# A change to a kernel

A Trainium2 kernel in Tile for eight cores. Each change is traced through the code before it is run; then its result is given, and at the end why.

## The inputs

From the reference program:

~~~python
D_MODEL = 1024
BATCH = 1
SEQ = 256
DEPTH = 2
N_MIXERS = 4
D_FF = 2816
N_MOD = 9
EPS = 1e-6
Q_BLOCK = 128
GRID_W = 64
POOL_WINDOWS = (2, 4, 8, 16)
N_POOL = len(POOL_WINDOWS)
POOL_GROUP = D_MODEL // N_POOL
DIFF_HEADS = 8
DIFF_HEAD_DIM = D_MODEL // DIFF_HEADS // 2
DIFF_V_DIM = 2 * DIFF_HEAD_DIM
ROPE_THETA = 500000.0
ROT_DIM = DIFF_HEAD_DIM // 4
GQA_HEADS = 8
GQA_KV_HEADS = 2
GQA_HEAD_DIM = D_MODEL // GQA_HEADS
GQA_GROUP = GQA_HEADS // GQA_KV_HEADS
GQA_Q_DIM = GQA_HEADS * GQA_HEAD_DIM
GQA_KV_DIM = GQA_KV_HEADS * GQA_HEAD_DIM
AXIAL_THETA = 10000.0
AXIAL_DIM = GQA_HEAD_DIM // 2
CONV_WIDTH = 3
kernel_name = "hybrid_interleaved_adaln_encoder"
_drawn_inputs = setup_float32
def setup_float32(seed: int = 0) -> dict:
    key = jax.random.key(0)
    ks = jax.random.split(key, 24)
    def nrm(k, shape, scale):
        return jax.random.normal(k, shape, jnp.float32) * scale
    D = D_MODEL
    return {
        "x": nrm(ks[0], (BATCH, SEQ, D), 1.0),
        "c": nrm(ks[1], (BATCH, D), 1.0),
        "mod_w": nrm(ks[2], (DEPTH, D, N_MOD * D), 0.5 * D ** -0.5),
        "mod_b": nrm(ks[3], (DEPTH, N_MOD * D), 0.02),
        "norm_g": 1.0 + nrm(ks[4], (DEPTH, 3, D), 0.1),
        "ffn_w_gu": nrm(ks[5], (DEPTH, 2, D, 2 * D_FF), D ** -0.5),
        "ffn_w_down": nrm(ks[6], (DEPTH, 2, D_FF, D), D_FF ** -0.5),
        "pool_w": nrm(ks[7], (N_POOL, POOL_GROUP, POOL_GROUP), POOL_GROUP ** -0.5),
        "pool_scale": 1.0 + nrm(ks[8], (D,), 0.1),
        "diff_w_qkv": nrm(ks[9], (D, 3 * D), D ** -0.5),
        "diff_lambda": nrm(ks[10], (4, DIFF_HEAD_DIM), 0.1),
        "diff_subln_g": 1.0 + nrm(ks[11], (DIFF_V_DIM,), 0.1),
        "diff_w_o": nrm(ks[12], (D, D), D ** -0.5),
        "gqa_w_qkv": nrm(ks[13], (D, GQA_Q_DIM + 2 * GQA_KV_DIM), D ** -0.5),
        "gqa_q_norm_g": 1.0 + nrm(ks[14], (GQA_HEAD_DIM,), 0.1),
        "gqa_k_norm_g": 1.0 + nrm(ks[15], (GQA_HEAD_DIM,), 0.1),
        "gqa_w_o": nrm(ks[16], (D, D), D ** -0.5),
        "conv_w_in": nrm(ks[17], (D, 3 * D), D ** -0.5),
        "conv_w": nrm(ks[18], (CONV_WIDTH, D), CONV_WIDTH ** -0.5),
        "conv_w_out": nrm(ks[19], (D, D), D ** -0.5),
        "final_g": 1.0 + nrm(ks[20], (D,), 0.1),
    }
def setup_float32(seed=0):
    import zlib
    import numpy as np
    out = dict(_drawn_inputs(seed))
    spreads = {}
    factors = {'diff_lambda': 2.956, 'diff_subln_g': 2.836}
    for name, (base, spread) in spreads.items():
        noise = np.random.default_rng([zlib.crc32(name.encode()), seed]).standard_normal(out[name].shape)
        drawn = base * np.exp(spread * noise) if base else spread * noise
        out[name] = __import__('jax').numpy.asarray(drawn.astype(out[name].dtype))
    for name, factor in factors.items():
        out[name] = (out[name] * factor).astype(out[name].dtype)
    return out
def setup_inputs():
    return {k: jnp.asarray(v).astype(jnp.bfloat16) for k, v in setup_float32(0).items()}
~~~

## The kernel

This version passes the check below. Parts that the changes do not touch are left out, as marked.

~~~python
import math
import ml_dtypes
import numpy as np
import concourse.bass as bass
from concourse import mybir
F32 = mybir.dt.float32
BF = mybir.dt.bfloat16
I32 = mybir.dt.int32
ACTF = mybir.ActivationFunctionType
OP = mybir.AluOpType
AX = mybir.AxisListType
CORES = ("core_a", "core_b", "hbm")
EPS = 1e-6
# ... lines 14 to 20 left out
        "diff_w_o": (CORES, None),
    }
def _tables():
    ident = np.eye(128, dtype=np.float32)
    rot = np.zeros((128, 128), np.float32)
    for b in (0, 64):
        for d in range(8):
# ... lines 28 to 34 stand in the diff
    sn = np.zeros((128, 256), np.float32)
    for b in (0, 64):
        for h in (0, 8):
            cs[b + h:b + h + 8] = np.cos(ang)
            sn[b + h:b + h + 8] = np.sin(ang)
    rope = np.concatenate([cs, sn], axis=1)
    pool = np.zeros((8, 2, 96), np.float32)
    for r in range(8):
        for s in range(2):
            t = 128 * s + 16 * r + np.arange(16)
            for g, w in enumerate((2, 4, 8, 16)):
                cnt = np.clip(t + w // 2, 0, 256) - np.clip(t - w // 2, 0, 256)
                pool[r, s, g * 16:(g + 1) * 16] = 1.0 / cnt
            tw = 128 * s + 16 * r - 8 + np.arange(32)
            pool[r, s, 64:96] = (tw >= 0) & (tw < 256)
# ... lines 50 to 55 stand in the diff
    cb_np, rope_np, pool_np = _tables()
    cb_d = nc.inline_tensor(cb_np, name="cb_tab")
    rope_d = nc.inline_tensor(rope_np, name="rope_tab")
    pool_d = nc.inline_tensor(pool_np, name="pool_tab")
    pid_s = nc.sync.partition_id()
    pid_v = nc.vector.partition_id()
    with (
        tc.sbuf_pool(name="wt", bufs=1) as W,
        tc.sbuf_pool(name="wk", bufs=2) as K,
        tc.psum_pool(name="ps", bufs=3) as PS,
    ):
        def wt(shape, dt, name, tag=None):
            return W.tile(shape, dt, name=name, tag=tag or name)
        def ps_gu(shape=(128, 512), dt=F32):
            return PS.tile(list(shape), dt, name="gu", tag="gu", bufs=3)
        def ps_y(shape=(128, 512), dt=F32):
            return PS.tile(list(shape), dt, name="yp", tag="yp", bufs=3)
        def ps_r(shape=(128, 512), dt=F32):
            return PS.tile(list(shape), dt, name="rd", tag="rd", bufs=2)
        x_sb = wt([128, 2, 1024], BF, "x_sb", "wg11")
        xn = wt([128, 2, 1024], BF, "xn", "wu11")
        xTp = wt([128, 8, 272], BF, "xTp", "wd11")
# ... lines 78 to 84 stand in the diff
        subg = wt([128, 1], BF, "subg")
        MP = ((0, 16), (16, 32), (48, 24))
        modw = [[None] * 3, [None] * 3]
        wg = [[None, None], [None, None]]
        wu = [[None, None], [None, None]]
        wd = [[None, None], [None, None]]
        late = {}
        def q_mod(l, i):
            b, n = MP[i]
            modw[l][i] = t = wt([128, n * 128], BF, f"modw{l}{i}", f"modw{i}")
            h = n * 64 if n > 16 else n * 128
            for k in range(0, n * 128, h):
                yield h * 128 * 2 / 3.3e5, t[:, k:k + h], ins["mod_w"][l][:, b * 128 + k:b * 128 + k + h]
        def q_gu(l, j, which):
            src = ins["ffn_w_gu"][l][j].rearrange("(c p) f -> p c f", p=128)
            t = (wg, wu)[which]
            t[l][j] = wt([128, 8, FF], BF, f"w{which}{l}{j}", f"w{'gu'[which]}{l}{j}")
            for k in range(0, 8, 4):
                yield 1.1, t[l][j][:, k:k + 4, :], src[:, k:k + 4, bass.ds(pid_s * FF + 2816 * which, FF)]
        def q_d(l, j):
            src = ins["ffn_w_down"][l][j]
# ... lines 106 to 111 stand in the diff
        def q_qkv():
            qsrc = ins["diff_w_qkv"].rearrange("(c p) f -> p c f", p=128)
            late["wqkv"] = t = wt([128, 8, 3, 128], BF, "wqkv")
            for i in range(3):
                yield 1.46, t[:, :, i, :], qsrc[:, :, bass.ds(pid_s * 128 + 1024 * i, 128)]
        def q_att():
            late["rope"] = t = wt([128, 512], F32, "rope")
            yield 0.8, t[:], rope_d[:, :]
            late["wo"] = t = wt([128, 1024], BF, "wo")
            yield 0.8, t[:], ins["diff_w_o"][:, :]
        def stream(*gens):
            for key, g in gens:
                for item in g:
                    yield key, item
                done.add(key)
        done = set()
        def pull(gen, budget=1e9, until=None, gate=None):
            while budget > 0 and (until is None or until not in done):
                got = next(gen, None)
                if got is None:
                    break
                _, (cost, o, i) = got
                ld = nc.sync.dma_start(out=o, in_=i)
                budget -= cost
                if gate is not None:
# ... lines 137 to 163 stand in the diff
        rs_out = [[wt([128, 8, 8, rs_w[i]], BF, f"rs{i}{s}") for s in range(2)] for i in range(5)]
        ag_out = [[wt([128, 8, 8, 16], BF, f"ag{i}{s}") for s in range(2)] for i in range(4)]
        fin_out = [wt([128, 1024], BF, f"fo{s}") for s in range(2)]
        shared = [t[:] for t in fin_out] + [t[:] for a in rs_out + ag_out + m_out for t in a]
# ... lines 168 to 198 stand in the diff
                n = MP[i][1]
                p = ps_r()
# ... lines 201 to 208 stand in the diff
                v.tensor_reduce(out=mod[l][:, b0:b0 + n], in_=m_out[l][i][:].rearrange("p r b -> p b r"),
                                axis=AX.X, op=OP.add)
                src = pt[l][:, b0:b0 + n]
                v.tensor_tensor(out=mod[l][:, b0:b0 + n], in0=mod[l][:, b0:b0 + n], in1=src, op=OP.add)
                for f, k in ((make_A, 0),) if i == 0 else ((make_G, 0), (make_A, 1), (make_G, 1)) if i == 1 else ((make_A, 2), (make_G, 2)):
                    f(l, k)
            v.memset(xTp[:, :, 0:8], 0.0)
            v.memset(xTp[:, :, 264:272], 0.0)
            v.memset(h0[:, :, 0:8], 0.0)
# ... lines 218 to 242 stand in the diff
            def blk(l, j):
                return mod[l][:, 8 * j:8 * j + 8]
            A = [[wt([128, 8], F32, f"A{l}{n}") for n in range(3)] for l in range(2)]
            B = [[blk(l, 3 * n) for n in range(3)] for l in range(2)]
            Gt = [[wt([128, 8], F32, f"G{l}{n}") for n in range(3)] for l in range(2)]
            def make_A(l, n):
                v.scalar_tensor_tensor(out=A[l][n][:], in0=blk(l, 3 * n + 1), scalar=1.0, in1=gT[l][n],
                                       op0=OP.add, op1=OP.mult)
            def make_G(l, n):
                g = blk(l, 3 * n + 2)
                if n == 1 and l == 0:
                    v.tensor_tensor(out=Gt[l][n][:], in0=g, in1=pscale, op=OP.mult)
                else:
                    v.tensor_scalar(out=Gt[l][n][:], in0=g, scalar1=0.5 if n != 1 else 1.0, scalar2=None, op0=OP.mult)
            mod_done(0, 0)
            def affine(eng, out, in_, a, b):
                if eng is sc:
# ... lines 260 to 278 stand in the diff
                    p = ps_gu()
                    ex = K.tile([128, n], F32, name="ex", tag="ex", bufs=3)
                    for k, w in enumerate((wg[l][j], wu[l][j])):
# ... lines 282 to 293 stand in the diff
                        for f in range(3):
                            m = 96 if f == 2 else 128
# ... lines 296 to 338 stand in the diff
                yield from norm_gather(xc[s][:], l, n, i, s)
            def final_chain(s):
                xc[s] = reduce_add(rs_out[4][s], xc[s][:], 16)
                h = K.tile([128, 8, 16], BF, name="hs", tag="hs", bufs=4)
                yield from norm(xc[s][:], 16, fing, None, h[:])
                p = ps_gu((16, 8, 128), BF)
                for c in range(8):
# ... lines 346 to 353 stand in the diff
                pw = late["pw"]
# ... lines 355 to 363 stand in the diff
                t16 = K.tile([128, 2, 16], F32, name="t16", tag="t16")
                v.tensor_tensor(out=t2[:, :, 1:32], in0=h[:, :, 0:31], in1=h[:, :, 1:32], op=OP.add)
                v.tensor_tensor(out=t4[:, :, 2:31], in0=t2[:, 2:8, 1:30], in1=t2[:, 2:8, 3:32], op=OP.add)
                v.tensor_tensor(out=t8[:, :, 4:29], in0=t4[:, 2:6, 2:27], in1=t4[:, 2:6, 6:31], op=OP.add)
                v.tensor_tensor(out=t16[:], in0=t8[:, 2:4, 4:20], in1=t8[:, 2:4, 12:28], op=OP.add)
                d = K.tile([128, 8, 16], F32, name="pd", tag="pd")
                parts = (t2[:, 0:2, 8:24], t4[:, 0:2, 8:24], t8[:, 0:2, 8:24], t16[:])
                for g in range(4):
                    v.tensor_tensor(out=d[:, 2 * g:2 * g + 2, :], in0=parts[g],
                                    in1=pinv[s][:, g, :].unsqueeze(1).to_broadcast([128, 2, 16]), op=OP.mult)
                db = K.tile([128, 8, 16], BF, name="pdb", tag="pdb")
                v.tensor_tensor(out=db[:], in0=d[:], in1=h[:, :, 8:24], op=OP.subtract)
                yield
                p = ps_r((128, 8, 16))
                for g in range(4):
                    for e in range(2):
                        for k in range(2):
                            pe.matmul(p[:, 2 * g + e, :], lhsT=pw[:, 2 * g + k, e * 128:(e + 1) * 128],
# ... lines 382 to 433 stand in the diff
            need("att")
            wqkv, rope, wo = late["wqkv"], late["rope"], late["wo"]
            lprod = K.tile([128, 2, 64], F32, name="lprod")
            lsum = K.tile([128, 2], F32, name="lsum")
            lexp = K.tile([128, 2], F32, name="lexp")
            nlam = wt([128, 1], F32, "nlam")
            lv = lamb[:].rearrange("p (a b d) -> p a b d", a=2, b=2)
            v.tensor_tensor(out=lprod[:], in0=lv[:, :, 0, :], in1=lv[:, :, 1, :], op=OP.mult)
            v.tensor_reduce(out=lsum[:], in_=lprod[:], axis=AX.X, op=OP.add)
            sc.activation(out=lexp[:], in_=lsum[:], func=ACTF.Exp)
            v.tensor_tensor(out=nlam[:], in0=lexp[:, 1:2], in1=lexp[:, 0:1], op=OP.subtract)
            v.tensor_scalar(out=nlam[:], in0=nlam[:], scalar1=-LAM_INIT, scalar2=None, op0=OP.add)
            qz = [wt([128, 2, 128], BF, f"qz{s}") for s in range(2)]
            kz = wt([128, 256], BF, "kz")
            vz = [wt([128, 128], BF, f"vz{s}") for s in range(2)]
            gsub = wt([128, 1], F32, "gsub")
            v.tensor_scalar(out=gsub[:], in0=subg[:], scalar1=1.0 - LAM_INIT, scalar2=None, op0=OP.mult)
            for s in range(2):
                v.memset(qz[s][:], 0.0)
            def qkv(s):
                hc = hcols(2, s)
                p = ps_gu()
                for i in range(2):
                    for c in range(8):
                        pe.matmul(p[:, i * 128:(i + 1) * 128], lhsT=wqkv[:, c, i, :], rhs=hc(c), start=c == 0, stop=c == 7)
# ... lines 459 to 464 stand in the diff
                vt = K.tile([128, 128], BF, name="vt", tag="vt")
                sc.activation(out=vt[:], in_=pv[:, 0:128], func=ACTF.Copy)
                pvt = ps_y((128, 128), BF)
                pe.transpose(pvt[:], vt[:], ident)
                v.tensor_copy(out=vz[s][:], in_=pvt[:])
                pr = ps_r((128, 2, 128))
                pe.matmul(pr[:], lhsT=rotT, rhs=qk[:], start=True, stop=True)
                cs = rope[:, s * 128:s * 128 + 128].unsqueeze(1).to_broadcast([128, 2, 128])
                sn = rope[:, 256 + s * 128:256 + s * 128 + 128].unsqueeze(1).to_broadcast([128, 2, 128])
                t1 = K.tile([128, 2, 128], F32, name="qt1", tag="hw")
                t2 = K.tile([128, 2, 128], F32, name="qt2", tag="t2")
                v.tensor_tensor(out=t1[:], in0=qk[:], in1=cs, op=OP.mult)
                v.tensor_tensor(out=t2[:], in0=pr[:], in1=sn, op=OP.mult)
                v.tensor_tensor(out=kz[:, s * 128:s * 128 + 128], in0=t1[:, 1, :], in1=t2[:, 1, :], op=OP.add)
                for h in range(2):
                    q = slice(64 * h, 64 * h + 64)
                    v.tensor_tensor(out=qz[s][q, h, :], in0=t1[q, 0, :], in1=t2[q, 0, :], op=OP.add)
            def attend(s):
                p = ps_gu((128, 2, 256))
# ... lines 484 to 490 stand in the diff
                    sc.activation(out=P[:, h, :], in_=p[:, h, :], func=ACTF.Exp, bias=nm[:, h:h + 1],
# ... lines 492 to 518 stand in the diff
                    for h in range(2):
# ... lines 520 to 542 stand in the diff
~~~

## The check

Each version is built for the chip and then run in the instruction-level simulator with its race detector on. The run must end, and the outputs must be finite and agree with the reference within bounds. A version can fail by a data race, a semaphore race, a deadlock, NaN or inf, wrong values, a read of memory that it has not written, or a refusal by the build. The simulator fills memory that was never written with NaN and refuses most reads of bytes that still belong to an earlier tile. Tile gives a tile its slot at its first write; tiles of one tag take their slots in the order in which the code first writes them, while other ready work may be reordered; a deadlock over slots is found when the kernel is built.

## Change 1, to the kernel above

~~~diff
--- before.py
+++ after.py
@@ -28,7 +28,13 @@
             rot[b + d, b + d + 8] = -1.0
             rot[b + d + 8, b + d] = 1.0
     cb = np.concatenate([ident, rot.T, np.full((128, 128), 1.0 / 1024, np.float32),
-                         np.full((128, 128), 1.0 / 128, np.float32)], axis=1)
+                         np.full((128, 128), 1.0 / 128, np.float32), np.zeros((128, 256), np.float32)], axis=1)
+    left = np.float32(EPS)
+    for k in range(3):
+        part = np.float32(ml_dtypes.bfloat16(left))
+        cb[k, 512:640] = part
+        left = np.float32(left - part)
+    cb[0:3, 640:768] = 1.0
     inv = 1.0 / (500000.0 ** (np.arange(0, 16, 2, dtype=np.float64) / 16))
     ang = np.arange(256)[None, :] * inv[:, None]
     cs = np.ones((128, 256), np.float32)
@@ -50,6 +56,10 @@
     pool = np.repeat(pool.reshape(8, 1, 192), 128, axis=1).reshape(1024, 192)
     return cb.astype(ml_dtypes.bfloat16), rope, np.ascontiguousarray(pool)
 def kernel(tc, ins, outs):
+    E = mybir.EngineType
+    with tc.manual_schedule(engines={E.PE, E.DVE, E.Activation, E.Pool, E.SP}):
+        _body(tc, ins, outs)
+def _body(tc, ins, outs):
     nc = tc.nc
     v, sc, pe, gp = nc.vector, nc.scalar, nc.tensor, nc.gpsimd
     G = [list(range(8))]
@@ -78,7 +88,7 @@
         h0 = wt([128, 8, 272], BF, "h0", "wqkv")
         c_sb = wt([128, 1], BF, "c_sb")
         lamb = wt([128, 256], BF, "lamb")
-        cb = wt([128, 512], BF, "cb")
+        cb = wt([128, 768], BF, "cb")
         tr1 = wt([128, 128], BF, "tr1")
         tr2 = wt([128, 128], BF, "tr2")
         poolt = wt([128, 192], F32, "poolt")
@@ -106,6 +116,10 @@
             t = wd[l][j] = wt([128, 3, 1024], BF, f"wd{l}{j}")
             yield 1.56, t[:, 0:2, :], src[0:256, :].rearrange("(a p) d -> p a d", p=128)
             yield 0.6, t[0:96, 2, :], src[256:352, :]
+        def q_small():
+            yield 0.3, poolt[:], pool_d[bass.ds(pid_s * 128, 128), :]
+            yield 0.2, lamb[:], ins["diff_lambda"].rearrange("a d -> (a d)").partition_broadcast(128)
+            yield 0.1, subg[:], ins["diff_subln_g"].rearrange("(p a) -> p a", a=1)
         def q_pool():
             late["pw"] = t = wt([128, 8, 256], BF, "pw")
             yield 1.6, t[:], ins["pool_w"].rearrange("g (k p) e -> p (g k) e", p=128)
@@ -137,27 +151,30 @@
                     tc.add_manual_dep(ld.ins, gate.ins.name,
                                       mybir.DependencyInfo(mybir.DependencyClass.Sync, mybir.DependencyReason.DATA),
                                       reason="the send goes first")
-        nc.sync.dma_start(out=c_sb[:], in_=ins["c"].rearrange("a p -> p a"))
-        for a in range(2):
-            nc.sync.dma_start(out=x_sb[:, a, :], in_=ins["x"][0][a * 128:(a + 1) * 128, :])
+        nc.sync.dma_start(out=x_sb[:, 0, :], in_=ins["x"][0][0:128, :])
+        sc.dma_start(out=c_sb[:], in_=ins["c"].rearrange("a p -> p a"))
+        nc.sync.dma_start(out=x_sb[:, 1, :], in_=ins["x"][0][128:256, :])
         sc.dma_start(out=cb[:], in_=cb_d[:, :])
+        first = stream((None, q_mod(0, 0)), (None, q_gu(0, 0, 0)))
+        pull(first)
         sc.dma_start(out=tr1[0:72, :], in_=ins["mod_b"][0].rearrange("(b p) -> b p", p=128))
         sc.dma_start(out=tr1[72:120, :], in_=ins["norm_g"].rearrange("l n (c p) -> (l n c) p", p=128))
-        first = stream((None, q_mod(0, 0)), (None, q_gu(0, 0, 0)))
-        pull(first)
+        sc.dma_start(out=tr2[0:72, :], in_=ins["mod_b"][1].rearrange("(b p) -> b p", p=128))
+        sc.dma_start(out=tr2[72:80, :], in_=ins["pool_scale"].rearrange("(c p) -> c p", p=128))
+        sc.dma_start(out=tr2[80:88, :], in_=ins["final_g"].rearrange("(c p) -> c p", p=128))
         rest = stream(("gu00", q_gu(0, 0, 1)), ("m01", q_mod(0, 1)), ("wd00", q_d(0, 0)), ("m02", q_mod(0, 2)),
+                      ("small", q_small()),
                       ("pw", q_pool()), ("gu01", q_gu(0, 1, 0)), ("gu01", q_gu(0, 1, 1)), ("wd01", q_d(0, 1)),
                       ("m10", q_mod(1, 0)), ("gu10", q_gu(1, 0, 0)), ("gu10", q_gu(1, 0, 1)), ("m11", q_mod(1, 1)),
                       ("wd10", q_d(1, 0)), ("m12", q_mod(1, 2)),
                       ("qkv", q_qkv()), ("att", q_att()), ("gu11", q_gu(1, 1, 0)), ("gu11", q_gu(1, 1, 1)),
                       ("wd11", q_d(1, 1)), ("end", iter(())))
-        sc.dma_start(out=tr2[0:72, :], in_=ins["mod_b"][1].rearrange("(b p) -> b p", p=128))
-        sc.dma_start(out=tr2[72:80, :], in_=ins["pool_scale"].rearrange("(c p) -> c p", p=128))
-        sc.dma_start(out=tr2[80:88, :], in_=ins["final_g"].rearrange("(c p) -> c p", p=128))
         ident = cb[:, 0:128]
         rotT = cb[:, 128:256]
         ones_d = cb[:, 256:384]
         ones_e = cb[:, 384:512]
+        eps3 = cb[0:3, 512:640]
+        one3 = cb[0:3, 640:768]
         m_in = [[wt([128, n], F32, f"m_in{l}{i}") for i, (_, n) in enumerate(MP)] for l in range(2)]
         m_out = [[wt([128, 8, n], F32, f"m_out{l}{i}") for i, (_, n) in enumerate(MP)] for l in range(2)]
         rs_w = [32, 16, 16, 16, 16]
@@ -168,31 +185,29 @@
         nsem = len(shared)
         with tc.collective(replica_groups=G, shared_outs=shared, sems=nsem) as cc:
             sems = list(cc.sems)
-            def send(out, src, budget=0.0, until=None, **kw):
+            def send(out, src, last, budget=0.0, until=None, **kw):
                 s = sems.pop(0)
                 inc = cc.remote_dma_broadcast_einops(out, src, remote_sem=s, **kw)
-                pull(rest, budget, until, gate=cc.last_trigger)
+                pull(rest, budget, until, gate=last)
                 cc.wait_inc(s, inc, acquire=[out])
-            def gather(out, src, budget=2.9):
-                send(out, src, repeat="R p c w -> S p R c w", budget=budget)
-            def scatter(out, src, budget=2.9):
-                send(out, src, rearrange="R p S c w -> S p R c w", budget=budget)
+            def gather(out, src, last, budget=2.9):
+                send(out, src, last, repeat="R p c w -> S p R c w", budget=budget)
+            def scatter(out, src, last, budget=2.9):
+                send(out, src, last, rearrange="R p S c w -> S p R c w", budget=budget)
             def need(key):
                 pull(rest, until=key)
-            def rsqrt(out, in_, scale=1.0):
-                w = in_.shape[-1]
-                m = K.tile([128, w], F32, name="nm_", tag=f"nm{w}")
+            def rsqrt(out, m):
+                w = m.shape[-1]
                 a = K.tile([128, w], F32, name="na_", tag=f"na{w}")
-                if scale == 1.0:
-                    v.tensor_scalar(out=m[:], in0=in_, scalar1=EPS, scalar2=None, op0=OP.add)
-                else:
-                    v.tensor_scalar(out=m[:], in0=in_, scalar1=scale, scalar2=EPS, op0=OP.mult, op1=OP.add)
-                v.tensor_scalar(out=out.bitcast(I32), in0=m[:].bitcast(I32), scalar1=-0.5, scalar2=1594953887.0,
+                v.tensor_scalar(out=out.bitcast(I32), in0=m.bitcast(I32), scalar1=-0.5, scalar2=1594953887.0,
                                 op0=OP.mult, op1=OP.add)
                 v.tensor_tensor(out=a[:], in0=out, in1=out, op=OP.mult)
-                v.tensor_tensor(out=a[:], in0=a[:], in1=m[:], op=OP.mult)
+                v.tensor_tensor(out=a[:], in0=a[:], in1=m, op=OP.mult)
                 v.scalar_tensor_tensor(out=a[:], in0=a[:], scalar=-2.25330509, in1=a[:], op0=OP.add, op1=OP.mult)
                 v.scalar_tensor_tensor(out=out, in0=a[:], scalar=2.28251872, in1=out, op0=OP.add, op1=OP.mult)
+            junk = wt([128, 2], F32, "junk")
+            v.memset(junk[:], 0.0)
+            sc.activation(out=junk[:], in_=junk[:], func=ACTF.Silu)
             cact = wt([128, 1], BF, "cact")
             sc.activation(out=cact[:], in_=c_sb[:], func=ACTF.Silu)
             def mod_part(l, i, **kw):
@@ -201,8 +216,8 @@
                 for b in range(n):
                     pe.matmul(p[:, b:b + 1], lhsT=modw[l][i][:, b * 128:(b + 1) * 128],
                               rhs=cact[:], start=True, stop=True)
-                v.tensor_copy(out=m_in[l][i][:], in_=p[:, 0:n])
-                send(m_out[l][i][:], m_in[l][i][:], repeat="R p b -> S p R b", **kw)
+                last = sc.activation(out=m_in[l][i][:], in_=p[:, 0:n], func=ACTF.Copy)
+                send(m_out[l][i][:], m_in[l][i][:], last, repeat="R p b -> S p R b", **kw)
             mod = [wt([128, 72], F32, f"mod{l}") for l in range(2)]
             def mod_done(l, i):
                 b0, n = MP[i]
@@ -218,25 +233,25 @@
             v.memset(h0[:, :, 264:272], 0.0)
             ss = wt([128, 2], F32, "ss")
             rst = wt([128, 2], F32, "rst")
-            for a in range(2):
-                sc.activation(out=xn[:, a, :], in_=x_sb[:, a, :], func=ACTF.Square, accum_out=ss[:, a:a + 1])
-            rsqrt(rst[:], ss[:], 1.0 / 1024)
+            sc.activation(out=xn[:, 0, :], in_=x_sb[:, 0, :], func=ACTF.Square, accum_out=ss[:, 0:1])
+            v.scalar_tensor_tensor(out=xn[:, 1, :], in0=x_sb[:, 1, :], scalar=1.0, in1=x_sb[:, 1, :],
+                                   op0=OP.mult, op1=OP.mult, accum_out=ss[:, 1:2])
+            v.tensor_scalar(out=ss[:], in0=ss[:], scalar1=1.0 / 1024, scalar2=EPS, op0=OP.mult, op1=OP.add)
+            rsqrt(rst[:], ss[:])
             for a in range(2):
                 v.tensor_scalar(out=xn[:, a, :], in0=x_sb[:, a, :], scalar1=rst[:, a:a + 1], scalar2=None, op0=OP.mult)
             mod_part(0, 0, budget=1e9, until="wd00")
-            xnp = []
-            for a in range(2):
-                p = ps_gu((128, 8, 128), BF)
-                for c in range(8):
-                    pe.transpose(p[:, c, :], xn[:, a, c * 128:(c + 1) * 128], ident)
-                xnp.append(p)
             pt = []
             for t, n in ((tr1, 120), (tr2, 88)):
                 p = ps_r((128, 1024), BF)
                 pe.transpose(p[:, 0:n], t[0:n, :], ident[0:n, 0:n])
                 s = wt([128, n], F32, f"pt{n}")
-                v.tensor_copy(out=s[:], in_=p[:, 0:n])
+                sc.activation(out=s[:], in_=p[:, 0:n], func=ACTF.Copy)
                 pt.append(s)
+            xnp = [ps_y((128, 4, 256), BF) for _ in range(2)]
+            for a in range(2):
+                for c in range(8):
+                    pe.transpose(xnp[c // 4][:, c % 4, a * 128:(a + 1) * 128], xn[:, a, c * 128:(c + 1) * 128], ident)
             gT = [[pt[0][:, 72 + (l * 3 + n) * 8:72 + (l * 3 + n) * 8 + 8] for n in range(3)] for l in range(2)]
             pscale = pt[1][:, 72:80]
             fing = pt[1][:, 80:88]
@@ -260,19 +275,19 @@
                     sc.activation(out=out, in_=in_, func=ACTF.Identity, scale=a, bias=b)
                 else:
                     v.tensor_scalar(out=out, in0=in_, scalar1=a, scalar2=b, op0=OP.mult, op1=OP.add)
-            for s in range(2):
-                for c in range(8):
-                    affine((sc, v)[c % 2], h0[:, c, 8 + 128 * s:136 + 128 * s],
-                           xnp[s][:, c, :], A[0][0][:, c:c + 1], B[0][0][:, c:c + 1])
-            for a in range(2):
-                p = ps_y((128, 8, 128), BF)
-                for c in range(8):
-                    pe.transpose(p[:, c, :], x_sb[:, a, c * 128:(c + 1) * 128], ident)
-                v.tensor_copy(out=xTp[:, :, 8 + 128 * a:136 + 128 * a], in_=p[:])
-            xw = [wt([128, 8, 32], F32, f"xw{s}") for s in range(2)]
-            for s in range(2):
-                v.tensor_copy(out=xw[s][:], in_=xTp[:, :, bass.ds(pid_v * 16 + 128 * s, 32)])
-            def ffn_up(hch, n, l, j):
+            for c in range(8):
+                affine((sc, v)[c % 2], h0[:, c, 8:264], xnp[c // 4][:, c % 4, :], A[0][0][:, c:c + 1], B[0][0][:, c:c + 1])
+            xw = [wt([128, 8, 32], BF, f"xw{s}") for s in range(2)]
+            def windows():
+                for a in range(2):
+                    p = ps_y((128, 8, 128), BF)
+                    for c in range(8):
+                        pe.transpose(p[:, c, :], x_sb[:, a, c * 128:(c + 1) * 128], ident)
+                    v.tensor_copy(out=xTp[:, :, 8 + 128 * a:136 + 128 * a], in_=p[:])
+                for s in range(2):
+                    v.tensor_copy(out=xw[s][:], in_=xTp[:, :, bass.ds(pid_v * 16 + 128 * s, 32)])
+            def ffn_gen(hch, n, l, j, ns, i_rs, s, budget=2.9, acts=(0, 2, 4, 6), until=None):
+                need(f"gu{l}{j}")
                 hid = K.tile([128, 3, n], BF, name="hid", tag=f"hid{n}")
                 for f in range(3):
                     m = 96 if f == 2 else 128
@@ -282,12 +297,15 @@
                         for c in range(8):
                             pe.matmul(p[0:m, k * n:(k + 1) * n], lhsT=w[:, c, f * 128:f * 128 + m], rhs=hch(c),
                                       start=c == 0, stop=c == 7)
-                    sc.activation(out=ex[0:m, :], in_=p[0:m, 0:n], func=ACTF.Silu)
+                        if k == 0:
+                            sc.activation(out=ex[0:m, :], in_=p[0:m, 0:n], func=ACTF.Silu)
+                            yield
                     v.tensor_tensor(out=hid[0:m, f, :], in0=ex[0:m, :], in1=p[0:m, n:2 * n], op=OP.mult)
-                return hid
-            def ffn_down(hid, ys, n, l, j, gate, cps):
+                    yield
+                need(f"wd{l}{j}")
                 w = 32 if n == 144 else 16
-                for cp in cps:
+                ys = K.tile([128, 8, 8, w], BF, name="ys", tag="ys")
+                for cp in range(4):
                     p = ps_y()
                     for h in range(2):
                         c = 2 * cp + h
@@ -296,43 +314,54 @@
                             pe.matmul(p[:, h * n:(h + 1) * n], lhsT=wd[l][j][0:m, f, c * 128:(c + 1) * 128],
                                       rhs=hid[0:m, f, :], start=f == 0, stop=f == 2)
                     for h in range(2):
-                        evac(h, ys, p[:, h * n:(h + 1) * n], 2 * cp + h, gate, w)
-            def evac(h, ys, src, c, gate, w):
+                        last = evac(2 * cp + h in acts, ys, p[:, h * n:(h + 1) * n], 2 * cp + h, Gt[l][ns], w)
+                    if cp == 3:
+                        scatter(rs_out[i_rs][s][:], ys[:], last, budget)
+                    yield
+            def evac(act, ys, src, c, gate, w):
                 view = bass.AP(src.tensor, src.offset, [list(src.ap[0]), [16, 8], [1, w]])
-                if h == 0:
-                    sc.activation(out=ys[:, :, c, :], in_=view, func=ACTF.Copy, scale=gate[:, c:c + 1])
-                else:
-                    v.tensor_scalar(out=ys[:, :, c, :], in0=view, scalar1=gate[:, c:c + 1], scalar2=None, op0=OP.mult)
+                if act:
+                    return sc.activation(out=ys[:, :, c, :], in_=view, func=ACTF.Copy, scale=gate[:, c:c + 1])
+                return v.tensor_scalar(out=ys[:, :, c, :], in0=view, scalar1=gate[:, c:c + 1], scalar2=None, op0=OP.mult)
+            def reduce_psum(rs, w, extra=None):
+                p = ps_r((128, 8, w))
+                if extra is not None:
+                    pe.matmul(p[:], lhsT=ident, rhs=extra, start=True, stop=False)
+                for r in range(8):
+                    pe.matmul(p[:], lhsT=ident, rhs=rs[:, r, :, :], start=r == 0 and extra is None, stop=r == 7)
+                return p
             def reduce_add(rs, x_old, w):
-                p = ps_r((128, 8, w))
-                for r in range(8):
-                    pe.matmul(p[:], lhsT=ident, rhs=rs[:, r, :, :], start=r == 0, stop=r == 7)
-                x = K.tile([128, 8, w], F32, name="xr", tag=f"xr{w}", bufs=4 if w == 16 else 2)
+                p = reduce_psum(rs, w)
+                x = K.tile([128, 8, w], F32, name="xr", tag=f"xr{w}", bufs=4)
                 v.tensor_tensor(out=x[:], in0=p[:], in1=x_old, op=OP.add)
                 return x
             def bc_c(t, w):
                 return t.unsqueeze(2).to_broadcast([128, 8, w])
-            def norm(x, w, a, b, out):
+            def norm(x, w, a, b, out, sq_act=False):
                 sq = K.tile([128, 8, w], BF, name="sq", tag=f"sq{w}")
-                v.tensor_tensor(out=sq[:], in0=x, in1=x, op=OP.mult)
-                yield
-                p = ps_r((128, w))
-                for c in range(8):
-                    pe.matmul(p[:], lhsT=ones_d, rhs=sq[:, c, :], start=c == 0, stop=c == 7)
+                if sq_act:
+                    sc.activation(out=sq[:], in_=x, func=ACTF.Square)
+                else:
+                    v.tensor_tensor(out=sq[:], in0=x, in1=x, op=OP.mult)
                 xa = K.tile([128, 8, w], F32, name="xa", tag=f"xa{w}")
                 v.tensor_tensor(out=xa[:], in0=x, in1=bc_c(a, w), op=OP.mult)
+                p = ps_r((128, w))
+                pe.matmul(p[:], lhsT=eps3, rhs=one3[:, 0:w], start=True, stop=False)
+                yield
+                for c in range(8):
+                    pe.matmul(p[:], lhsT=ones_d, rhs=sq[:, c, :], start=False, stop=c == 7)
                 r = K.tile([128, w], F32, name="rs", tag=f"rs{w}")
                 rsqrt(r[:], p[:])
+                yield
                 rb = r[:].unsqueeze(1).to_broadcast([128, 8, w])
                 if b is None:
-                    v.tensor_tensor(out=out, in0=xa[:], in1=rb, op=OP.mult)
-                else:
-                    v.tensor_tensor(out=xa[:], in0=xa[:], in1=rb, op=OP.mult)
-                    v.tensor_tensor(out=out, in0=xa[:], in1=b, op=OP.add)
+                    return v.tensor_tensor(out=out, in0=xa[:], in1=rb, op=OP.mult)
+                v.tensor_tensor(out=xa[:], in0=xa[:], in1=rb, op=OP.mult)
+                return v.tensor_tensor(out=out, in0=xa[:], in1=b, op=OP.add)
             def norm_gather(x, l, n, i, s):
                 h = K.tile([128, 8, 16], BF, name="hs", tag="hs", bufs=4)
-                yield from norm(x, 16, A[l][n][:], bc_c(B[l][n], 16), h[:])
-                gather(ag_out[i][s][:], h[:])
+                last = yield from norm(x, 16, A[l][n][:], bc_c(B[l][n], 16), h[:])
+                gather(ag_out[i][s][:], h[:], last)
             xc = [None, None]
             def chain(i_rs, s, l, n, i):
                 xc[s] = reduce_add(rs_out[i_rs][s], xc[s][:], 16)
@@ -346,8 +375,8 @@
                     pe.transpose(p[:, c, :], h[:, c, :], ident)
                 ft = K.tile([16, 8, 128], BF, name="ft", tag="ys")
                 sc.activation(out=ft[:, 0:4, :], in_=p[:, 0:4, :], func=ACTF.Copy)
-                v.tensor_copy(out=ft[:, 4:8, :], in_=p[:, 4:8, :])
-                send(fin_out[s][:], ft[:].rearrange("p c d -> p (c d)"), repeat="R p f -> S (R p) f")
+                last = v.tensor_copy(out=ft[:, 4:8, :], in_=p[:, 4:8, :])
+                send(fin_out[s][:], ft[:].rearrange("p c d -> p (c d)"), last, repeat="R p f -> S (R p) f")
             pinv = [poolt[:, 96 * s:96 * s + 64].rearrange("p (g t) -> p g t", g=4) for s in range(2)]
             pmask = [poolt[:, 96 * s + 64:96 * s + 96] for s in range(2)]
             def pool_chain(s):
@@ -355,9 +384,14 @@
                 bm = wt([128, 8, 32], F32, f"bm{s}")
                 v.tensor_tensor(out=bm[:], in0=bc_c(B[0][1], 32),
                                 in1=pmask[s].unsqueeze(1).to_broadcast([128, 8, 32]), op=OP.mult)
-                x1 = reduce_add(rs_out[0][s], xw[s][:], 32)
+                x1 = reduce_psum(rs_out[0][s], 32, xw[s][:])
                 h = K.tile([128, 8, 32], F32, name="hw", tag="hw")
-                yield from norm(x1[:], 32, A[0][1][:], bm[:], h[:])
+                xk = K.tile([128, 8, 16], F32, name="xk", tag="xk")
+                g = norm(x1[:], 32, A[0][1][:], bm[:], h[:], sq_act=True)
+                next(g)
+                sc.activation(out=xk[:], in_=x1[:, :, 8:24], func=ACTF.Copy)
+                yield
+                yield from g
                 t2 = K.tile([128, 8, 32], F32, name="t2", tag="t2")
                 t4 = K.tile([128, 6, 32], F32, name="t4", tag="t4")
                 t8 = K.tile([128, 4, 32], F32, name="t8", tag="t8")
@@ -382,52 +416,48 @@
                                       rhs=db[:, 2 * g + k, :], start=k == 0, stop=k == 1)
                 x2 = K.tile([128, 8, 16], F32, name="x2", tag="x2")
                 v.tensor_tensor(out=x2[:], in0=p[:], in1=bc_c(Gt[0][1][:], 16), op=OP.mult)
-                v.tensor_tensor(out=x2[:], in0=x2[:], in1=x1[:, :, 8:24], op=OP.add)
+                v.tensor_tensor(out=x2[:], in0=x2[:], in1=xk[:], op=OP.add)
                 xc[s] = x2
                 yield from norm_gather(x2[:], 0, 2, 0, s)
             def hcols(i, s):
                 return lambda c: ag_out[i][s][:, :, c, :]
-            def step(g):
-                if g is not None:
+            def run(*order):
+                for g in order:
                     next(g, None)
-            def finish(g):
-                if g is not None:
-                    for _ in g:
-                        pass
-            def ffn(hch, n, l, j, ns, i_rs, s, prev, budget=2.9):
-                need(f"gu{l}{j}")
-                hid = ffn_up(hch, n, l, j)
-                step(prev)
-                need(f"wd{l}{j}")
-                ys = K.tile([128, 8, 8, 32 if n == 144 else 16], BF, name="ys", tag="ys")
-                ffn_down(hid, ys, n, l, j, Gt[l][ns], (0, 1))
-                finish(prev)
-                ffn_down(hid, ys, n, l, j, Gt[l][ns], (2, 3))
-                scatter(rs_out[i_rs][s][:], ys[:], budget)
-            mod_part(0, 1, budget=1e9, until="m02")
-            nc.sync.dma_start(out=poolt[:], in_=pool_d[bass.ds(pid_s * 128, 128), :])
-            sc.dma_start(out=lamb[:], in_=ins["diff_lambda"].rearrange("a d -> (a d)").partition_broadcast(128))
-            sc.dma_start(out=subg[:], in_=ins["diff_subln_g"].rearrange("(p a) -> p a", a=1))
+            def pair(f, ch):
+                run(f, f, ch, f, ch, f, ch, f, f)
+                for _ in f:
+                    pass
+            fa = ffn_gen(lambda c: h0[:, c, 0:144], 144, 0, 0, 0, 0, 0, 4.0)
+            run(*[fa] * 6)
+            mod_part(0, 1, budget=1e9, until="small")
             mod_done(0, 1)
-            ffn(lambda c: h0[:, c, 0:144], 144, 0, 0, 0, 0, 0, None, 4.0)
+            windows()
+            run(*[fa] * 4)
+            fb = ffn_gen(lambda c: h0[:, c, 128:272], 144, 0, 0, 0, 0, 1, acts=range(8))
+            run(*[fb] * 6)
+            need("m02")
             mod_part(0, 2)
+            need("pw")
+            pa = pool_chain(0)
+            run(pa, fb, pa, fb, fb, fb, pa, pa)
             mod_done(0, 2)
-            ca = pool_chain(0)
-            ffn(lambda c: h0[:, c, 128:272], 144, 0, 0, 0, 0, 1, ca)
-            cbn = pool_chain(1)
-            ffn(hcols(0, 0), 128, 0, 1, 2, 1, 0, cbn)
+            pb = pool_chain(1)
+            run(pb, pa, pb, pa, pb, pa)
+            fa = ffn_gen(hcols(0, 0), 128, 0, 1, 2, 1, 0)
+            run(pb)
+            run(pb)
+            run(fa, fa, pb, fa, pb, fa, fa, fa, pb, pb)
             need("m10")
             mod_part(1, 0)
+            run(*[fa] * 4)
             mod_done(1, 0)
-            ca = chain(1, 0, 1, 0, 1)
-            ffn(hcols(0, 1), 128, 0, 1, 2, 1, 1, ca)
+            pair(ffn_gen(hcols(0, 1), 128, 0, 1, 2, 1, 1), chain(1, 0, 1, 0, 1))
             need("m11")
             mod_part(1, 1)
             mod_done(1, 1)
-            cbn = chain(1, 1, 1, 0, 1)
-            ffn(hcols(1, 0), 128, 1, 0, 0, 2, 0, cbn)
-            ca = chain(2, 0, 1, 1, 2)
-            ffn(hcols(1, 1), 128, 1, 0, 0, 2, 1, ca)
+            pair(ffn_gen(hcols(1, 0), 128, 1, 0, 0, 2, 0), chain(1, 1, 1, 0, 1))
+            pair(ffn_gen(hcols(1, 1), 128, 1, 0, 0, 2, 1), chain(2, 0, 1, 1, 2))
             need("m12")
             mod_part(1, 2)
             mod_done(1, 2)
@@ -459,6 +489,7 @@
                 pv = ps_y()
                 for c in range(8):
                     pe.matmul(pv[:, 0:128], lhsT=wqkv[:, c, 2, :], rhs=hc(c), start=c == 0, stop=c == 7)
+                yield
                 qk = K.tile([128, 2, 128], BF, name="qk", tag="qk")
                 sc.activation(out=qk[:, 0, :], in_=p[:, 0:128], func=ACTF.Copy, scale=0.125)
                 v.tensor_copy(out=qk[:, 1, :], in_=p[:, 128:256])
@@ -484,7 +515,9 @@
                 for h in range(2):
                     pe.matmul(p[:, h, :], lhsT=qz[s][:, h, :], rhs=kz[:], start=True, stop=True)
                 nm = K.tile([128, 2], F32, name="nm", tag="nm")
-                v.tensor_reduce(out=nm[:], in_=p[:], axis=AX.X, op=OP.max, negate=True)
+                for h in range(2):
+                    v.tensor_reduce(out=nm[:, h:h + 1], in_=p[:, h, :], axis=AX.X, op=OP.max, negate=True)
+                yield
                 P = K.tile([128, 2, 256], BF, name="P", tag="xa32")
                 sm = K.tile([128, 2], F32, name="sm", tag="sm")
                 for h in range(2):
@@ -492,27 +525,31 @@
                                   accum_out=sm[:, h:h + 1])
                 rc = K.tile([128, 2], F32, name="rc", tag="rc")
                 v.reciprocal(out=rc[:], in_=sm[:])
-                v.tensor_tensor(out=rc[:, 1:2], in0=rc[:, 1:2], in1=nlam[:], op=OP.mult)
                 dg = K.tile([128, 2, 128], BF, name="dg", tag="dg")
-                for h in range(2):
-                    v.tensor_scalar(out=dg[:, h, :], in0=ident, scalar1=rc[:, h:h + 1], scalar2=None, op0=OP.mult)
+                v.tensor_scalar(out=dg[:, 0, :], in0=ident, scalar1=rc[:, 0:1], scalar2=None, op0=OP.mult)
+                v.tensor_scalar(out=dg[:, 1, :], in0=ident, scalar1=rc[:, 1:2], scalar2=nlam[:], op0=OP.mult, op1=OP.mult)
+                yield
                 pa = ps_gu((128, 2, 128))
                 for k in range(2):
                     for h in range(2):
                         pe.matmul(pa[:, k, :], lhsT=P[:, h, k * 128:(k + 1) * 128], rhs=dg[:, h, :], start=h == 0, stop=h == 1)
                 aT = K.tile([128, 2, 128], BF, name="aT", tag="aT")
                 v.tensor_copy(out=aT[:], in_=pa[:])
+                yield
                 po = ps_r((128, 128))
                 for k in range(2):
                     pe.matmul(po[:], lhsT=vz[k][:], rhs=aT[:, k, :], start=k == 0, stop=k == 1)
                 oq = K.tile([128, 128], BF, name="oq", tag="oq")
                 sc.activation(out=oq[:], in_=po[:], func=ACTF.Square)
-                pm = ps_r((128, 128))
-                pe.matmul(pm[:], lhsT=ones_e, rhs=oq[:], start=True, stop=True)
+                yield
+                pm = ps_y((128, 128))
+                pe.matmul(pm[:], lhsT=eps3, rhs=one3, start=True, stop=False)
+                pe.matmul(pm[:], lhsT=ones_e, rhs=oq[:], start=False, stop=True)
                 ro = K.tile([128, 128], F32, name="ro", tag="ro")
                 rsqrt(ro[:], pm[:])
                 on = K.tile([128, 128], BF, name="on", tag="on")
                 v.scalar_tensor_tensor(out=on[:], in0=po[:], scalar=gsub[:], in1=ro[:], op0=OP.mult, op1=OP.mult)
+                yield
                 y = K.tile([128, 8, 8, 16], BF, name="ys", tag="ys")
                 for cp in range(4):
                     p = ps_y()
@@ -520,23 +557,26 @@
                         c = 2 * cp + h
                         pe.matmul(p[:, h * 128:(h + 1) * 128], lhsT=wo[:, c * 128:(c + 1) * 128], rhs=on[:], start=True, stop=True)
                     for h in range(2):
-                        evac(h, y, p[:, h * 128:(h + 1) * 128], 2 * cp + h, Gt[1][1], 16)
-                scatter(rs_out[3][s][:], y[:])
-            cbn = chain(2, 1, 1, 1, 2)
-            step(cbn)
-            qkv(0)
-            finish(cbn)
-            qkv(1)
-            attend(0)
-            attend(1)
-            junk = K.tile([128, 2], F32, name="junk")
+                        last = evac(h == 0, y, p[:, h * 128:(h + 1) * 128], 2 * cp + h, Gt[1][1], 16)
+                scatter(rs_out[3][s][:], y[:], last)
+            qa = qkv(0)
+            run(qa)
+            cb2 = chain(2, 1, 1, 1, 2)
+            run(cb2, cb2, cb2, cb2)
+            run(qa)
+            qb = qkv(1)
+            run(qb, qb)
+            aa, ab = attend(0), attend(1)
+            run(aa, ab, aa, ab)
             sc.activation(out=junk[:], in_=nlam[:].to_broadcast([128, 2]), func=ACTF.Silu)
+            for _ in range(5):
+                run(aa, ab)
             ca = chain(3, 0, 1, 2, 3)
-            finish(ca)
-            cbn = chain(3, 1, 1, 2, 3)
-            ffn(hcols(3, 0), 128, 1, 1, 2, 4, 0, cbn)
+            run(*[ca] * 4)
+            pair(ffn_gen(hcols(3, 0), 128, 1, 1, 2, 4, 0), chain(3, 1, 1, 2, 3))
             ca = final_chain(0)
-            ffn(hcols(3, 1), 128, 1, 1, 2, 4, 1, ca)
+            pair(ffn_gen(hcols(3, 1), 128, 1, 1, 2, 4, 1), ca)
             nc.sync.dma_start(out=outs[0][0][0:128, :], in_=fin_out[0][:])
-            finish(final_chain(1))
+            for _ in final_chain(1):
+                pass
             nc.sync.dma_start(out=outs[0][0][128:256, :], in_=fin_out[1][:])
~~~

### Trace

1. The hunks in order.
- `_tables`: `cb` grows to 768 columns; three EPS parts and ones in rows 0:3.
- `kernel`: the body runs under `tc.manual_schedule` for five engines.
- `cb` tile to [128, 768]; `q_small` loads `poolt`, `lamb`, `subg`; input DMAs reordered.
- `send`, `gather`, `scatter` take `last` as the gate of `pull`.
- `rsqrt` takes `m` with EPS already inside; `junk` is now a `wt` tile.
- `mod_part` evacuates on ACT; square sums are split over ACT and DVE; `xnp` becomes two `yp` tiles of (128,4,256) BF.
- `xw` is BF and filled in `windows()`; `ffn_gen` is a generator.
- `reduce_psum`, `norm` with an EPS matmul, `norm_gather` returning through `yield from`.
- `pool_chain` reads `x1` from PSUM and copies `xk`.
- The driver interleaves generators with `run` and `pair`; `mod_done(0, 2)` moves.
- `qkv` and `attend` gain yields; `pm` moves to `yp`.

2. EPS table. Concatenation gives 128+128+128+128+256 = 768 columns, which matches the tile. `eps3 = cb[0:3, 512:640]` is [3,128] and `one3` is [3,128], both BF at partition 0. The product is the sum of three bf16 parts of 1e-6 in every output element. In `norm`, `start=True` on that matmul clears the bits and the eight `start=False` matmuls add. Operands and shapes agree.

3. PSUM operands. `rsqrt(r[:], p[:])` reads `m` from PSUM: the first op has one input, `a*m` has one PSUM input, the rest are SBUF. `xa = x * bc_c(a)` has `x1` in PSUM and `a` in SBUF. In `attend`, `on` reads `po` from PSUM and `ro` from SBUF. The Trainium skill's PSUM page allows VectorE at most one tensor input from PSUM, and none of these exceeds it. The square of `x1` is on ACT, which avoids two PSUM inputs there.

4. Startup PSUM. `xnp` tiles are 4*256*2 = 2048 bytes, one bank each, so two of three `yp` slots. Index `xnp[c // 4][:, c % 4, a*128:...]` covers c = 0 (tile 0, row 0), c = 5 (tile 1, row 1) and c = 7 (tile 1, row 3). `affine` reads all 256 columns into `h0[:, c, 8:264]`, the same 256 columns the two earlier halves covered.

5. First `ffn_gen`. For each f there are two yields, so `run(*[fa] * 6)` ends with the sixth yield, after the f = 2 product. `mod_done(0, 1)` then writes `Gt[0][0]`, `A[0][1]`, `Gt[0][1]` through the tuple for i == 1. `run(*[fa] * 4)` runs cp 0 to 3, whose `evac` reads `Gt[0][0]`. The gate is written before use. `windows()` also precedes `pool_chain`, so `xw` is filled before `extra=xw[s][:]`.

6. Does `poolt` arrive before `pinv` is read? `mod_part(0, 1, budget=1e9, until="small")` pulls through `q_small`, so its DMA into `poolt` is issued before `bm`. That is closed by the `("small", q_small())` entry.

7. `pool_chain(0)`, stop by stop, as driven by `run(pa, fb, pa, fb, fb, fb, pa, pa)`, in which `pa` occurs four times.
- Call 1: `bm`, `x1` into `rd`, `next(g)` (sq, xa with `A[0][1]`, EPS matmul), `xk`, then the plain `yield`.
- Call 2: `yield from g` resumes after the first yield of `norm`; eight matmuls, `rsqrt`, second yield.
- Call 3: `norm` ends and writes `h`; t2, t4, t8, t16, `d`, `db`; then the `yield` after `db`.
- Call 4: `p = ps_r((128, 8, 16))`, the pool matmuls, `x2`, the `xk` add, then `yield from norm_gather(x2[:], 0, 2, 0, s)`.

Call 4 thus enters `norm` with `a = A[0][2][:]` and issues `v.tensor_tensor(out=xa[:], in0=x, in1=bc_c(a, w), op=OP.mult)` before that `norm` first yields.

8. Who has written `A[0][2]` by then? Its only writer is `make_A(l, n)` with l = 0, n = 2. `mod_done` calls it only in the last tuple, `((make_A, 2), (make_G, 2))`, for i == 2. The calls so far are `mod_done(0, 0)` (A 0) and `mod_done(0, 1)` (G 0, A 1, G 1). `mod_done(0, 2)` stands on the line after that `run`. `mod_part(0, 2)` came earlier but only sends `m_in`; it does not reduce `m_out` into `mod` columns 48:72, nor form A.
`A[0][2]` takes `blk(0, 7)`, columns 56:64, inside the third part (48, 24), so no earlier part supplies it. Its tile has its own tag `A02` and no other write in the printed lines.

9. Could scheduling repair this? Both the read and the write are `v` instructions, and DVE is among the engines given to `manual_schedule`. Even with free reordering, a read traced before its writer takes no read-after-write edge; it becomes a read that the write must follow. So the multiply takes [128,8] FP32 words that no instruction has written. In the version before the change, `mod_done(0, 2)` preceded `ca = pool_chain(0)`; moving it below the fourth `pa` step removed that order. `B[0][2]` is read only after the third stop of `norm_gather`, in a later `run`, hence after `mod_done(0, 2)`; only `A[0][2]` is early.

10. `rd` slots with two chains. After `pa` call 4 its norm tile is live. `pb` call 1 takes the other slot for `x1` and needs another for its EPS matmul. Is that a deadlock? `x1` is last read by `xk` on ACT, which needs only sq's queue place and the `x1` matmuls, so that slot comes free without PE advancing. Slots come from the free pool at first write, so the EPS matmul can take it. No cycle follows from these lines.

11. Remaining places. `rc[:, 1:2]` and `nlam` are both FP32 pointer scalars in SBUF. `junk` is cleared before its Silu. `pair` gives `ch` three runs, which cover the three stops of `norm_gather` up to its gather. Nothing earlier than step 7 is met.

12. Forecast: the certain fault is the DVE multiply for `xa` in `pool_chain(0)` reading `A[0][2]` before `mod_done(0, 2)` writes it, on every schedule. It should surface first as a read of never-written memory, with NaN spread as the nearest alternative label and a refusal at build as a lesser one.

Verdict before the run: it reads memory that it has not written, or goes out of bounds (chance of passing: 4 in 100).

### Result

The version read memory that it had not written, or went out of bounds.

~~~text
concourse.bass_interp.WorkerFailure: Worker process crashed during simulation: 1 (exit code 1), 2 (exit code 1), 3 (exit code 1), 4 (exit code 1), 5 (exit code 1), 6 (exit code 1), 7 (exit code 1), 8 (exit code 1)
Worker 1 raised RuntimeError: Attempt to read data for sbuf tensor A02_252 (id: 66) accessed memory that's uninitialized
(The other workers' errors are in this exception's `raised`, and on stderr.)
~~~

## Trying a fix

Steps 7 to 9 found this fault. The message's tensor `A02_252` is `A[0][2]`, which the fourth `pa` step multiplies into `xa` before `mod_done(0, 2)`. The repair has to supply that call before the fourth step; the first three need only earlier parts.

~~~diff
--- before.py
+++ after.py
@@ -441,6 +441,7 @@
             need("pw")
             pa = pool_chain(0)
-            run(pa, fb, pa, fb, fb, fb, pa, pa)
+            run(pa, fb, pa, fb, fb, fb, pa)
             mod_done(0, 2)
+            run(pa)
             pb = pool_chain(1)
             run(pb, pa, pb, pa, pb, pa)
~~~

`make_A(0, 2)` now precedes the only early read of `A[0][2]`, and `mod_part(0, 2)` has already announced the send it awaits. Generator counts, PSUM tile order and sends stay the same; only DVE instructions change places, so no new slot cycle should arise. The second chain, `pb`, already came later. The remaining risk is a later fault that this crash hid, such as a race in the interleaved tail. A pass is likely. Chance of passing: 87 in 100.

The patched version passed the check.

The pass confirms that `A[0][2]` is now written before its first read and that the crash hid no other fault the check reports; the patched version was not run on a chip. The patch cures the fault. The DVE work on `x2` that follows the pool matmuls now queues behind `mod_done(0, 2)`. A `yield` before `norm_gather` in `pool_chain`, with the resumes recounted, could keep that work ahead.

## Why change 1 failed

The rule comes from the check: a VectorE read of SBUF bytes that no instruction has written is refused. A read traced before its writer gets no dependency on it. The kernel before the change was protected by calling `mod_done(0, 2)` ahead of `ca = pool_chain(0)`.

On a chip (not run) the code settles the harm: the multiply would use whatever bytes the tile held instead of the modulated scale, so one block's normalised activations would be wrong.

The trace in hindsight. Steps 7 and 8 decided it, and the patched version bears them out: moving `mod_done(0, 2)` ahead of the fourth resume was enough. The count of four and columns 56:64 within 48:72 recount correctly.

Step 9 is false in "the third stop of `norm_gather`": `norm` yields twice, so there are two stops, and `B[0][2]` is read on the third resume. Step 11 is false in "the three stops of `norm_gather`": again two stops, with the gather on the third resume.

Step 10 leaves out that `xa` on DVE also reads `x1`, so its slot waits for DVE as well as `xk`. The failing run reached the simulator and the patched version passed, so the build found no slot deadlock in either. The finding rests on no left-out line.

To carry over. When a generator is stepped by hand and its steps or the calls between them move, count the resumes up to each call that writes a parameter tile and check that no step before that call already reads the tile, including the opening part of a nested generator.
